# A change to a kernel

A Trainium2 kernel in Tile for eight cores. Each change is traced through the code before it is run; then its result is given, and at the end why.

## The inputs

From the reference program:

~~~python
D_MODEL = 1024
BATCH = 1
SEQ = 256
DEPTH = 2
N_MIXERS = 2
N_A_LAYERS = (DEPTH + 1) // 2
N_B_LAYERS = DEPTH // 2
N_VRES = max(N_B_LAYERS - 1, 0)
D_FF = 2816
CHUNK = 128
D_SGU = 2 * D_MODEL
SGU_GROUPS = 16
SGU_GROUP_DIM = D_SGU // SGU_GROUPS
RWKV_HEAD = 64
RWKV_HEADS = D_MODEL // RWKV_HEAD
DECAY_LORA = 64
AAA_LORA = 64
MV_LORA = 32
GATE_LORA = 160
GN_EPS = 64e-5
LN_EPS = 1e-5
DN_ALPHA = (2 * DEPTH) ** 0.25
DN_BETA = (8 * DEPTH) ** -0.25
kernel_name = "hybrid_sgu_rwkv7_macaron_deepnorm"
_first_inputs = setup_float32
_narrow_inputs = setup_float32
~~~

The reference program's inputs, by name, type and shape, before any split over the cores:

~~~text
x: bfloat16 [1, 256, 1024]
ln_g: bfloat16 [2, 3, 1024]
ln_b: bfloat16 [2, 3, 1024]
ffn_w_in: bfloat16 [2, 2, 1024, 5632]
ffn_w_out: bfloat16 [2, 2, 2816, 1024]
sgu_w_in: bfloat16 [1, 1024, 4096]
sgu_b_in: bfloat16 [1, 4096]
sgu_ln_g: bfloat16 [1, 2048]
sgu_ln_b: bfloat16 [1, 2048]
sgu_w_sp: bfloat16 [1, 16, 128, 128]
sgu_b_sp: bfloat16 [1, 16, 128]
sgu_w_out: bfloat16 [1, 2048, 1024]
rwkv_mu: bfloat16 [1, 6, 1024]
rwkv_w_rkv: bfloat16 [1, 3, 1024, 1024]
rwkv_w0: bfloat16 [1, 1024]
rwkv_w1: bfloat16 [1, 1024, 64]
rwkv_w2: bfloat16 [1, 64, 1024]
rwkv_a0: bfloat16 [1, 1024]
rwkv_a1: bfloat16 [1, 1024, 64]
rwkv_a2: bfloat16 [1, 64, 1024]
rwkv_v0: bfloat16 [0, 1024]
rwkv_v1: bfloat16 [0, 1024, 32]
rwkv_v2: bfloat16 [0, 32, 1024]
rwkv_g1: bfloat16 [1, 1024, 160]
rwkv_g2: bfloat16 [1, 160, 1024]
rwkv_k_k: bfloat16 [1, 1024]
rwkv_k_a: bfloat16 [1, 1024]
rwkv_r_k: bfloat16 [1, 16, 64]
rwkv_gn_g: bfloat16 [1, 1024]
rwkv_gn_b: bfloat16 [1, 1024]
rwkv_w_o: bfloat16 [1, 1024, 1024]
~~~

## The kernel

This version passes the check below. Parts that the changes do not touch are left out, as marked.

~~~python
import numpy as np
import ml_dtypes
from concourse import mybir
import concourse.bass as bass
BF = mybir.dt.bfloat16
F32 = mybir.dt.float32
I32 = mybir.dt.int32
ACT = mybir.ActivationFunctionType
OP = mybir.AluOpType
AX = mybir.AxisListType
ALPHA = 4.0 ** 0.25
LN_EPS = 1e-5
# ... lines 13 to 36 left out
    }
def _constants():
    i = np.arange(128)
    eye = np.eye(128)
# ... lines 41 to 60 stand in the diff
    sb = tc.sbuf_pool(name="persist", bufs=1)
    wk = tc.sbuf_pool(name="work", bufs=2)
    ps = tc.psum_pool(name="psum", bufs=1)
    with sb as P, wk as W, ps as PS:
        _build(tc, nc, ins, out, P, W, PS)
class _Task:
# ... lines 67 to 74 stand in the diff
        self.live.append(task)
        return task
    def rel(self, what):
        self.room[what] += 1
    def run(self):
        while self.live:
            task = min((k for k in self.live if not self._blocked(k)), key=lambda k: k.t)
            if isinstance(task.on, str):
# ... lines 83 to 88 stand in the diff
                task.end = task.t
                self.live.remove(task)
                continue
            if isinstance(got, tuple) and got[0] == "acq":
                task.on = got[1]
            elif isinstance(got, tuple):
                eng, busy, lat = got
                start = max(task.t, self.free.get(eng, 0.0))
                self.free[eng] = start + busy
                task.t = start + busy + lat
            elif isinstance(got, _Task):
                task.on = got
            else:
                task.t = max(task.t, got)
    def _blocked(self, task):
        on = task.on
        if on is None:
            return False
        if isinstance(on, str):
            return self.room[on] == 0
        if on.end is None:
            return True
        task.t, task.on = max(task.t, on.end), None
        return False
def _build(tc, nc, ins, out, P, W, PS):
    V, A, G, T, S = nc.vector, nc.scalar, nc.gpsimd, nc.tensor, nc.sync
    cst = _constants()
    NM = cst.shape[1]
    cdram = nc.inline_tensor(cst.reshape(128, NM * 128), name="consts")
# ... lines 118 to 126 stand in the diff
    w_out = [P.tile([128, 3, 1024], BF, name=f"w_out{f}") for f in range(4)]
    def load_ffn_in(f, n):
        i, j = f // 2, f % 2
        src = ins["ffn_w_in"][i, j].rearrange("(p c) e -> p c e", p=128)
        for cc in range(0, 8, n):
            for g in range(2):
                S.dma_start(out=w_in[f][:, cc:cc + n, g * 352:(g + 1) * 352],
                            in_=src[:, cc:cc + n, bass.ds(pid * 352 + g * 2816, 352)])
    def load_ffn_out(f, eng):
        so = ins["ffn_w_out"][f // 2, f % 2]
# ... lines 137 to 149 stand in the diff
    for g in (1, 0):
        for cc in range(0, 8, 2):
            S.dma_start(out=su_w[:, cc:cc + 2, g * 256:(g + 1) * 256],
                        in_=src[:, cc:cc + 2, bass.ds(pid * 256 + g * 2048, 256)])
    su_bu = P.tile([128, 2], BF, name="su_bu")
    su_bv = P.tile([1, 256], BF, name="su_bv")
    S.dma_start(out=su_bu[:], in_=ins["sgu_b_in"][0:1, bass.ds(pid * 256, 256)].rearrange("o (g p) -> p (o g)", p=128))
# ... lines 157 to 164 stand in the diff
    S.dma_start(out=su_g[:], in_=ins["sgu_ln_g"][:].rearrange("o (g p) -> p (o g)", p=128))
    su_lb = P.tile([128, 2, 128], BF, name="su_lb")
    S.dma_start(out=su_lb[:].rearrange("p a b -> p (a b)"), in_=ins["sgu_ln_b"][0].partition_broadcast(128))
    for k in range(2):
        S.dma_start(out=su_o[:, k], in_=ins["sgu_w_out"][0, k * 128:(k + 1) * 128])
    load_ffn_in(1, 1)
# ... lines 171 to 177 stand in the diff
    l1 = P.tile([128, 8, 288], BF, name="l1")
    S.dma_start(out=l1[:, :, 0:64], in_=ins["rwkv_w1"][0].rearrange("(p c) e -> p c e", p=128))
    S.dma_start(out=l1[:, :, 64:128], in_=ins["rwkv_a1"][0].rearrange("(p c) e -> p c e", p=128))
    S.dma_start(out=l1[:, :, 128:288], in_=ins["rwkv_g1"][0].rearrange("(p c) e -> p c e", p=128))
    mu = P.tile([128, 6, 8], BF, name="mu")
    S.dma_start(out=mu[:], in_=ins["rwkv_mu"][0].rearrange("j (p c) -> p j c", p=128))
    l2 = P.tile([128, 3, 128], BF, name="l2")
    S.dma_start(out=l2[0:64, 0], in_=ins["rwkv_w2"][0])
    S.dma_start(out=l2[64:128, 0], in_=ins["rwkv_a2"][0])
    S.dma_start(out=l2[:, 1], in_=ins["rwkv_g2"][0, 0:128])
    S.dma_start(out=l2[0:32, 2], in_=ins["rwkv_g2"][0, 128:160])
    rv = P.tile([128, 8], BF, name="rv")
    for n, nm in enumerate(["rwkv_w0", "rwkv_a0", "rwkv_k_k", "rwkv_k_a", "rwkv_gn_g", "rwkv_gn_b"]):
        S.dma_start(out=rv[:, n:n + 1], in_=ins[nm][:].rearrange("o (p q) -> p (o q)", p=128))
    S.dma_start(out=rv[:, 6:7], in_=ins["rwkv_r_k"][0].rearrange("h (n q) -> (h n) q", q=1))
    wo = P.tile([128, 1024], BF, name="wo")
    S.dma_start(out=wo[:], in_=ins["rwkv_w_o"][0])
# ... lines 195 to 207 left out
    V.tensor_copy(lngf[:], lng[:])
    V.tensor_copy(lnbf[:], lnb[:])
    xhl = [P.tile([128, 2, 8, 16], BF, name=f"xhl{h}") for h in range(2)]
    def mmt(shape=(128, 512), dt=F32, tag="mm", bufs=4):
# ... lines 212 to 223 stand in the diff
        yield "DVE", 0.13, 0.1
        V.scalar_tensor_tensor(xhl[h][:, 1], src, ALPHA, xhl[h][:, 0], op0=OP.mult, op1=OP.subtract)
        yield "DVE", 0.2, 0.1
    def x_transpose(h):
        yield "acq", "mm"
        pt = mmt((128, 8, 128), BF)
# ... lines 230 to 244 stand in the diff
        t = W.tile(shape, F32, name=tag + "t", tag=tag + "t", bufs=1)
        V.tensor_scalar(out=y[:].bitcast(I32), in0=v[:].bitcast(I32), scalar1=-0.5, scalar2=1597463007.0, op0=OP.mult, op1=OP.add)
        yield "DVE", 0.08, 0.13
        for _ in range(2):
# ... lines 249 to 256 left out
            V.scalar_tensor_tensor(y[:], t[:], 1.5, y[:], op0=OP.add, op1=OP.mult)
# ... lines 258 to 260 left out
    def send(dst, srcap, **kw):
        cc, sems = cc_box
        s = sems.pop()
        inc = cc.remote_dma_broadcast_einops(dst, srcap, remote_sem=s, **kw)
        cc.wait_inc(s, inc, acquire=[dst])
    def reduce_scatter(b, h, po):
        part = W.tile([128, 8, 8, 16], BF, name="part", tag=f"part{h}", bufs=1)
        pv = part[:].rearrange("p s c t -> p c s t")
        V.tensor_copy(pv[:, 0:4], po[0][:].rearrange("p c (s t) -> p c s t", s=8))
        A.copy(pv[:, 4:8], po[1][:].rearrange("p c (s t) -> p c s t", s=8))
# ... lines 271 to 279 stand in the diff
        for n in range(2):
            T.matmul(py, C[:, C_EYE], xhl[h][:, n].rearrange("p c t -> p (c t)"), start=n == 0, stop=False)
        for r in range(8):
            T.matmul(py, C[:, C_QEYE if scaled else C_EYE], recv[b][h][:, r], start=False, stop=r == 7)
        yield "PE", 0.6, 0.2
        yy = W.tile([128, 2, 8, 16], BF, name="yy", tag=f"yy{h}", bufs=1)
        A.activation(yy[:, 1], py3, ACT.Square)
        V.tensor_copy(yy[:, 0], py3)
        yield "DVE", 0.2, 0.15
        for c in range(8):
            T.matmul(pst, C[:, C_MEAN], yy[:, :, c], start=c == 0, stop=c == 7)
        yield "PE", 0.25, 0.25
        m2 = W.tile([128, 16], F32, name="m2", tag=f"m2{h}", bufs=1)
# ... lines 293 to 302 left out
        fill = [lambda: V.tensor_tensor(y[:], py3, bc(mean[:]), op=OP.subtract),
                lambda: V.tensor_tensor(y[:], y[:], gb(lngf[:, b]), op=OP.mult)]
        r = yield from rsqrt(v, [128, 16], f"lr{h}", fill)
        V.tensor_tensor(y[:], y[:], bc(r[:]), op=OP.mult)
        yield "DVE", 0.2, 0.13
        if b < NB - 1:
            V.tensor_tensor(xs[b][h][:], y[:], gb(lnbf[:, b]), op=OP.add)
            yield "DVE", 0.2, 0.1
            send(xg[b][h][:].rearrange("p r c t -> p r (c t)"), xs[b][h][:].rearrange("p c t -> p (c t)"),
                 repeat="R p f -> S p R f")
            def residual():
                V.tensor_tensor(y[:], y[:], gb(lnbf[:, b]), op=OP.add)
# ... lines 315 to 321 stand in the diff
            yield "DVE", 0.2, 0.1
            yield "acq", "mm"
            pf = mmt((16, 8, 128), BF)
            for c in range(8):
                T.transpose(pf[:, c], yb[:, c], C[:, C_EYE])
            yield "PE", 0.6, 0.2
            fv = fin[h][:].rearrange("t (p c) -> t c p", c=8)
            V.tensor_copy(fv[:, 0:4], pf[:, 0:4])
            A.copy(fv[:, 4:8], pf[:, 4:8])
# ... lines 331 to 337 stand in the diff
            yield tasks[0]
        yield "acq", "po"
        po = [PS.tile([128, 4, 128], F32, name=f"po{i}", tag="po", bufs=2) for i in range(2)]
        n = len(acts)
        for k in range(n):
            if tasks:
                yield tasks[k]
            wv = wtiles[k].rearrange("f (p c) -> f c p", c=8)
            for c in range(8):
# ... lines 347 to 369 stand in the diff
                for c in range(8):
# ... lines 371 to 377 stand in the diff
        yield from reduce_scatter(b, h, po)
        yield from ln_gather(b, h, True)
    def contiguous(b, h):
        xc = W.tile([128, 8, 129], BF, name="xc", tag=f"xc{h}", bufs=1)
        src = xg[b - 1][h][:].rearrange("p r c t -> p c r t")
        for cp, lo in ((V.tensor_copy, 0), (A.copy, 4)):
            cp(xc[:, lo:lo + 4, 1:129].rearrange("p c (r t) -> p c r t", t=16), src[:, lo:lo + 4])
# ... lines 385 to 390 left out
    def sgu_prep():
        V.tensor_copy(sug[:], su_g[:])
        V.tensor_copy(subu[:], su_bu[:])
        yield "acq", "mm"
        pt = mmt((128, 2, 128), BF)
        for g in range(2):
            T.transpose(pt[:, g], su_sp[:, g], C[:, C_EYE])
        yield "PE", 0.2, 0.2
        V.tensor_tensor(suWT[:], pt[:], C[:, C_IU].unsqueeze(1).to_broadcast([128, 2, 128]), op=OP.mult)
        M.rel("mm")
        yield "DVE", 0.33, 0.1
        yield "acq", "mm"
        pc = mmt((128, 2, 128))
        for g in range(2):
            T.matmul(pc[:, g], su_lb[:, g], suWT[:, g], start=True, stop=False)
            T.matmul(pc[:, g], ones, su_bsp[:, g], start=False, stop=True)
        yield "PE", 0.3, 0.2
        V.tensor_copy(suc[:], pc[:])
        M.rel("mm")
        yield "DVE", 0.33, 0.1
    def sgu(b, h):
# ... lines 412 to 423 left out
        def stats():
# ... lines 425 to 447 left out
            V.scalar_tensor_tensor(vv[:], ss[:, 1:2], LN_EPS, m2[:], op0=OP.add, op1=OP.subtract)
            yield "DVE", 0.08, 0.13
            r = yield from rsqrt(vv, [128, 1], f"sr{h}")
            V.tensor_scalar(out=vn[:].rearrange("p a b -> p (a b)"), in0=v[:], scalar1=ss[:, 0:1], scalar2=r[:, 0:1],
                            op0=OP.subtract, op1=OP.mult)
            yield "DVE", 0.3, 0.1
        vn = W.tile([128, 2, 128], BF, name="vn", tag=f"vn{h}", bufs=1)
        st = M.spawn(stats(), M.now + 0.2)
        for g in range(2):
            yield "acq", "mm"
            pu = mmt((128, 128))
# ... lines 459 to 465 stand in the diff
            yield "ACT", 0.16, 0.0
        yield st
        um = W.tile([128, 2, 128], BF, name="um", tag=f"um{h}", bufs=1)
        tm = W.tile([128, 2, 128], F32, name="tm", tag=f"tm{h}", bufs=1)
        def mix(g):
            yield "acq", "mm"
            pm = mmt((128, 128))
            T.matmul(pm[:], vn[:, g], suWT[:, g], start=True, stop=True)
            yield "PE", 0.06, 0.2
            V.scalar_tensor_tensor(tm[:, g], pm[:], sug[:, g:g + 1], suc[:, g], op0=OP.mult, op1=OP.add)
            M.rel("mm")
# ... lines 477 to 479 left out
        tasks = [M.spawn(mix(g)) for g in range(2)]
# ... lines 481 to 483 left out
    rvf = P.tile([128, 16], F32, name="rvf")
# ... lines 485 to 489 left out
    def rwkv_prep():
        V.tensor_copy(rvf[:, 0:7], rv[:, 0:7])
        V.tensor_copy(muf[:], mu[:])
        yield "DVE", 0.2, 0.13
        V.tensor_scalar(out=rvf[:, 8:10], in0=rvf[:, 0:2], scalar1=0.5, scalar2=None, op0=OP.mult)
        yield "DVE", 0.1, 0.5
        mcol = lambda j, c: muf[:, j, c:c + 1]
        for j, (lo, hi) in ((3, (0, 64)), (4, (64, 128)), (5, (128, 288))):
            for c in range(8):
                A.mul(lB[:, c, lo:hi], l1[:, c, lo:hi], mcol(j, c))
                yield "ACT", 0.18, 0.35
        for q in range(4):
            V.tensor_tensor(lA[:, 2 * q:2 * q + 2], l1[:, 2 * q:2 * q + 2], lB[:, 2 * q:2 * q + 2], op=OP.subtract)
            yield "DVE", 0.4, 0.4
        for n in (1, 0, 2):
            for c in range(8):
                A.mul(rkB[:, n, c], rk_w[:, n, c], mcol(n, c))
                yield "ACT", 0.18, 0.35
            for q in range(2):
# ... lines 509 to 518 stand in the diff
        else:
            V.tensor_copy(xc[:, :, 0:1], xg[b - 1][0][:, 7, :, 15:16])
        yield "DVE", 0.7, 0.1
        def proj(dst, wA, wB):
# ... lines 523 to 538 stand in the diff
            M.rel("mm")
            yield "ACT", 0.16, 0.1
            yield "acq", "mm"
            pw = mmt((128, 128))
            T.matmul(pw[:], l2[0:64, 0], lw[0:64], start=True, stop=True)
            yield "acq", "mm"
            pa = mmt((128, 128))
            T.matmul(pa[:], l2[64:128, 0], lw[64:128], start=True, stop=True)
            yield "PE", 0.12, 0.2
            A.activation(tw[:], pw[:], ACT.Tanh, bias=rvf[:, 8:9], scale=0.5)
            A.activation(ta[:], pa[:], ACT.Tanh, bias=rvf[:, 9:10], scale=0.5)
            M.rel("mm")
# ... lines 551 to 567 stand in the diff
        yield from proj(pk[:], lambda c: rkA[:, 1, c], lambda c: rkB[:, 1, c])
        kk, q, kf = wt("kk"), wt("q"), wt("kf")
        ks = wt("ks")
        kk2 = wt("kk2", dt=BF)
# ... lines 572 to 582 stand in the diff
            T.matmul(pn[:], C[:, C_HEAD], kk2[:], start=True, stop=True)
            yield "PE", 0.06, 0.2
            V.tensor_scalar(out=q[:], in0=pn[:], scalar1=1e-24, scalar2=None, op0=OP.max)
            M.rel("mm")
            yield "DVE", 0.2, 0.13
            V.reciprocal(q[:], q[:])
            yield "DVE", 0.2, 0.13
# ... lines 590 to 596 stand in the diff
            V.tensor_scalar(out=kf[:], in0=aT[:], scalar1=-1.0, scalar2=rvf[:, 3:4], op0=OP.add, op1=OP.mult)
            yield "DVE", 0.3, 0.1
            V.scalar_tensor_tensor(kf[:], kf[:], 1.0, ks[:], op0=OP.add, op1=OP.mult)
            yield "DVE", 0.2, 0.13
            V.tensor_tensor(kT[:], kf[:], En[:], op=OP.mult)
            yield "DVE", 0.2, 0.1
        t_key = M.spawn(keys(), M.now + 0.2)
        yield "acq", "mm"
        pr = mmt((128, 128))
        yield from proj(pr[:], lambda c: rkA[:, 0, c], lambda c: rkB[:, 0, c])
        rs = wt("rs")
        rkr = wt("rkr", dt=BF)
        def recept():
            A.copy(rs[:], pr[:])
# ... lines 611 to 617 stand in the diff
            yield "DVE", 0.2, 0.1
        t_rec = M.spawn(recept(), M.now + 0.2)
        vN, vT, base = wt("vN", dt=BF), wt("vT", dt=BF), wt("base")
        yield "acq", "mm"
        pvv = mmt((128, 128))
# ... lines 623 to 633 stand in the diff
            yield "ACT", 0.2, 0.1
            yield "acq", "mm"
            ptv = mmt((128, 128), BF)
            T.transpose(ptv[:], vN[:], C[:, C_EYE])
            yield "PE", 0.06, 0.2
            A.copy(vT[:], ptv[:])
            M.rel("mm")
            yield "ACT", 0.2, 0.1
            yield t_rec
            yield "acq", "mm"
            pb = mmt((128, 128))
            T.matmul(pb[:], C[:, C_HEAD], rkr[:], start=True, stop=True)
# ... lines 646 to 653 left out
        def gate():
            for n, (lo, m) in enumerate(((128, 128), (256, 32))):
                yield "acq", "mm"
                pgx = mmt((128, 128))
                yield from proj(pgx[0:m], lambda c: lA[:, c, lo:lo + m], lambda c: lB[:, c, lo:lo + m])
                yield "PE", 0.0, 0.2
                A.activation(sg[0:m, n], pgx[0:m], ACT.Tanh, scale=0.5)
                M.rel("mm")
                yield "ACT", 0.16, 0.1
                V.tensor_scalar(out=sgb[0:m, n], in0=sg[0:m, n], scalar1=0.5, scalar2=0.5, op0=OP.mult, op1=OP.add)
                yield "DVE", 0.2, 0.1
            yield "acq", "mm"
            pgt = mmt((128, 128))
            T.matmul(pgt[:], l2[:, 1], sgb[:, 0], start=True, stop=False)
            T.matmul(pgt[:], l2[0:32, 2], sgb[0:32, 1], start=False, stop=True)
            yield "PE", 0.12, 0.2
# ... lines 670 to 741 stand in the diff
        yield "acq", "mm"
        prh = mmt((128, 2, 64))
        for hd in range(2):
            T.matmul(prh[:, hd], AkT[:, hd], vN[:, sl[hd]], start=True, stop=True)
        yield "PE", 0.1, 0.2
        rhs = wt("rhs", (128, 2, 64), BF)
        if h == 0:
            V.tensor_copy(rhs[:], prh[:])
            M.rel("mm")
            yield "DVE", 0.2, 0.1
        else:
            rs32 = wt("rs32", (128, 2, 64))
            V.tensor_copy(rs32[:], prh[:])
            M.rel("mm")
            yield "DVE", 0.2, 0.1
            for hd in range(2):
                yield "acq", "mm"
                pq = mmt((128, 64))
                T.matmul(pq[:], aqT[sl[hd]], S0b[sl[hd]], start=True, stop=True)
# ... lines 761 to 775 stand in the diff
            T.matmul(py[:, hd], RbT[:, hd], U[:, hd], start=True, stop=False)
            T.matmul(py[:, hd], RkT[:, hd], vN[:, sl[hd]], start=False, stop=True)
        yield "PE", 0.2, 0.2
        Y = wt("Y", (128, 2, 64))
        if h == 1:
            V.tensor_copy(Y[:], py[:])
            M.rel("mm")
            yield "DVE", 0.2, 0.1
            for hd in range(2):
                yield "acq", "mm"
                pq = mmt((128, 64))
                T.matmul(pq[:], rT[sl[hd]], S0b[sl[hd]], start=True, stop=True)
# ... lines 788 to 790 left out
        else:
# ... lines 792 to 794 left out
            def state():
                yield "acq", "mm"
                pbn = mmt((128, 2, 128), BF)
                T.transpose(pbn[:, 0], bT[:], C[:, C_EYE])
                T.transpose(pbn[:, 1], kT[:], C[:, C_EYE])
                yield "PE", 0.15, 0.2
                bkN = wt("bkN", (128, 2, 128), BF)
                A.copy(bkN[:], pbn[:])
                M.rel("mm")
                yield "ACT", 0.3, 0.1
                yield "acq", "mm"
                pS = mmt((128, 64))
                for hd in range(2):
                    T.matmul(pS[sl[hd]], bkN[:, 0, sl[hd]], U[:, hd], start=True, stop=False)
                    T.matmul(pS[sl[hd]], bkN[:, 1, sl[hd]], vN[:, sl[hd]], start=False, stop=True)
                yield "PE", 0.15, 0.2
# ... lines 811 to 817 stand in the diff
        yield "DVE", 0.2, 0.13
        for hd in range(2):
            V.bn_aggr(mv[:, hd], bs[:, hd])
        yield "DVE", 0.2, 0.13
        V.tensor_scalar(out=gv[:], in0=mv[:, :, 1], scalar1=GN_EPS, scalar2=None, op0=OP.add)
        yield "DVE", 0.08, 0.13
        r = yield from rsqrt(gv, [128, 2], f"gr{h}")
        yn = wt("yn", dt=BF)
        for hd in range(2):
            V.tensor_scalar(out=yn[:, sl[hd]], in0=Y[:, hd], scalar1=mv[:, hd, 0:1], scalar2=r[:, hd:hd + 1],
                            op0=OP.subtract, op1=OP.mult)
        yield "DVE", 0.25, 0.1
        yield "acq", "mm"
        pyt = mmt((128, 128), BF)
        T.transpose(pyt[:], yn[:], C[:, C_EYE])
        yield "PE", 0.06, 0.2
        yield t_gate
        o1, oT = wt("o1"), wt("oT", dt=BF)
        V.scalar_tensor_tensor(o1[:], pyt[:], rvf[:, 4:5], base[:], op0=OP.mult, op1=OP.add)
        M.rel("mm")
        yield "DVE", 0.2, 0.13
        V.tensor_tensor(oT[:], o1[:], gT[:], op=OP.mult)
        yield "DVE", 0.2, 0.1
        po = yield from out_proj([wo[:]], [oT[:]])
# ... lines 842 to 850 stand in the diff
        yield from ffn(3, h, 2)
        yield prep[1]
        yield from rwkv(4, h)
        yield from ffn(5, h, 3)
    E = mybir.EngineType
# ... lines 856 to 862 stand in the diff
~~~

## The check

Each version is built for the chip and then run in the instruction-level simulator with its race detector on. The run must end, and the outputs must be finite and agree with the reference within bounds. A version can fail by a data race, a semaphore race, a deadlock, NaN or inf, wrong values, a read of memory that it has not written, or a refusal by the build. The simulator fills memory that was never written with NaN and refuses most reads of bytes that still belong to an earlier tile. Tile gives a tile its slot at its first write; tiles of one tag take their slots in the order in which the code first writes them, while other ready work may be reordered; a deadlock over slots is found when the kernel is built.

## Change 1, to the kernel above

~~~diff
--- before.py
+++ after.py
@@ -41,20 +41,16 @@
     mats = [eye, 0.25 * eye, np.full((128, 128), 1.0 / 1024.0)]
     same_head = (i[:, None] // 64) == (i[None, :] // 64)
     mats.append(same_head)
+    mats.append(i[:, None] <= i[None, :])
     mats.append(i[:, None] < i[None, :])
-    mats.append(i[:, None] <= i[None, :])
-    mats.append(i[:, None] > i[None, :])
-    for lv in range(7):
-        b = 1 << lv
-        t, s = i[:, None], i[None, :]
-        mats.append((t // (2 * b) == s // (2 * b)) & (t % (2 * b) >= b) & (s % (2 * b) < b))
-    hs = np.zeros((128, 128))
-    hs[:, 0] = i < 64
-    hs[:, 1] = i >= 64
-    mats.append(hs)
+    t, s = i[:, None], i[None, :]
+    pair = (t // 2 == s // 2) & (t > s)
+    mats += [pair, pair.T]
+    for b in (2, 8, 32):
+        mats.append((t // (4 * b) == s // (4 * b)) & (t // b > s // b))
     mats.append(np.ones((128, 128)))
     return np.stack([np.asarray(m, np.float32) for m in mats], axis=1).astype(ml_dtypes.bfloat16)
-C_EYE, C_QEYE, C_MEAN, C_HEAD, C_SU, C_IU, C_SL, C_LV, C_HSEL, C_ONES = 0, 1, 2, 3, 4, 5, 6, 7, 14, 15
+C_EYE, C_QEYE, C_MEAN, C_HEAD, C_IU, C_SU, C_L0, C_L0T, C_R, C_ONES = 0, 1, 2, 3, 4, 5, 6, 7, 8, 11
 def kernel(tc, ins, outs):
     nc = tc.nc
     out = outs[0] if len(outs[0].shape) == 2 else outs[0][0]
@@ -67,8 +63,8 @@
     def __init__(self, gen, t):
         self.gen, self.t, self.end, self.on = gen, t, None, None
 class _Merge:
-    def __init__(self):
-        self.live, self.free, self.now = [], {}, 0.0
+    def __init__(self, keep_warm):
+        self.live, self.free, self.now, self.keep_warm = [], {}, 0.0, keep_warm
         self.room = {"mm": 4, "po": 1}
     def spawn(self, gen, t=None):
         task = _Task(gen, self.now if t is None else t)
@@ -83,6 +79,10 @@
                 self.room[task.on] -= 1
                 task.t, task.on = max(task.t, self.now), None
             self.now = task.t
+            idle = int((self.now - self.free.get("PE", 0.7)) / 0.06)
+            if idle > 0:
+                self.keep_warm(idle)
+                self.free["PE"] = self.free.get("PE", 0.7) + 0.06 * idle
             try:
                 got = next(task.gen)
             except StopIteration:
@@ -118,9 +118,11 @@
     x_in = ins["x"][0]
     xin = [W.tile([128, 1024], BF, name="xin", tag="xc") for h in range(2)]
     C = P.tile([128, NM, 128], BF, name="C")
+    S.dma_start(out=C[:, 0], in_=cdram[:, 0:128])
     A.dma_start(out=xin[0][:], in_=x_in[0:128, :])
-    S.dma_start(out=C[:, 0:3].rearrange("p a b -> p (a b)"), in_=cdram[:, 0:3 * 128])
     A.dma_start(out=xin[1][:], in_=x_in[128:256, :])
+    zeros = P.tile([128, 128], BF, name="zeros")
+    G.memset(zeros[:], 0.0)
     pid = S.partition_id()
     dpid = V.partition_id()
     w_in = [P.tile([128, 8, 704], BF, name=f"w_in{f}") for f in range(4)]
@@ -137,13 +139,14 @@
         for k in range(2):
             eng.dma_start(out=w_out[f][:, k], in_=so[k * 128:(k + 1) * 128])
         eng.dma_start(out=w_out[f][0:96, 2], in_=so[256:352])
-    load_ffn_in(0, 4)
+    load_ffn_in(0, 2)
+    load_ffn_out(0, S)
+    S.dma_start(out=C[:, 1:3].rearrange("p a b -> p (a b)"), in_=cdram[:, 128:3 * 128])
     lng = P.tile([128, 6, 8], BF, name="lng")
     lnb = P.tile([128, 6, 8], BF, name="lnb")
     for i in range(2):
-        A.dma_start(out=lng[:, 3 * i:3 * i + 3], in_=ins["ln_g"][i].rearrange("j (p c) -> p j c", p=128))
-        A.dma_start(out=lnb[:, 3 * i:3 * i + 3], in_=ins["ln_b"][i].rearrange("j (p c) -> p j c", p=128))
-    load_ffn_out(0, A)
+        S.dma_start(out=lng[:, 3 * i:3 * i + 3], in_=ins["ln_g"][i].rearrange("j (p c) -> p j c", p=128))
+        S.dma_start(out=lnb[:, 3 * i:3 * i + 3], in_=ins["ln_b"][i].rearrange("j (p c) -> p j c", p=128))
     su_w = P.tile([128, 8, 512], BF, name="su_w")
     su_o = P.tile([128, 2, 1024], BF, name="su_o")
     src = ins["sgu_w_in"][0].rearrange("(p c) e -> p c e", p=128)
@@ -157,8 +160,8 @@
     S.dma_start(out=su_bv[:], in_=ins["sgu_b_in"][0:1, bass.ds(pid * 256 + 2048, 256)])
     su_sp = P.tile([128, 2, 128], BF, name="su_sp")
     S.dma_start(out=su_sp[:], in_=ins["sgu_w_sp"][0].rearrange("g t s -> t g s"))
-    S.dma_start(out=C[:, 3:7].rearrange("p a b -> p (a b)"), in_=cdram[:, 3 * 128:7 * 128])
-    S.dma_start(out=C[:, 14:NM].rearrange("p a b -> p (a b)"), in_=cdram[:, 14 * 128:NM * 128])
+    S.dma_start(out=C[:, 3:5].rearrange("p a b -> p (a b)"), in_=cdram[:, 3 * 128:5 * 128])
+    S.dma_start(out=C[:, C_ONES], in_=cdram[:, C_ONES * 128:(C_ONES + 1) * 128])
     su_bsp = P.tile([1, 2, 128], BF, name="su_bsp")
     S.dma_start(out=su_bsp[:], in_=ins["sgu_b_sp"][:])
     su_g = P.tile([128, 2], BF, name="su_g")
@@ -171,7 +174,7 @@
     load_ffn_out(1, S)
     load_ffn_in(2, 1)
     load_ffn_out(2, S)
-    S.dma_start(out=C[:, 7:14].rearrange("p a b -> p (a b)"), in_=cdram[:, 7 * 128:14 * 128])
+    S.dma_start(out=C[:, 5:C_ONES].rearrange("p a b -> p (a b)"), in_=cdram[:, 5 * 128:C_ONES * 128])
     rk_w = P.tile([128, 3, 8, 128], BF, name="rk_w")
     for n in (1, 0, 2):
         S.dma_start(out=rk_w[:, n], in_=ins["rwkv_w_rkv"][0, n].rearrange("(p c) e -> p c e", p=128))
@@ -212,12 +215,15 @@
         return PS.tile(list(shape), dt, name=tag, tag=tag, bufs=bufs)
     def mmt(shape=(128, 512), dt=F32, tag="mm", bufs=4):
         return PS.tile(list(shape), dt, name=tag, tag=tag, bufs=bufs)
-    xT0 = [W.tile([128, 8, 128], BF, name="xT0", tag=f"part{h}", bufs=1) for h in range(2)]
+    xT0 = W.tile([128, 8, 256], BF, name="xT0", tag="xT0", bufs=1)
     def xap(b, h, c):
-        if b == 0:
-            return xT0[h][:, c]
         return xg[b - 1][h][:, :, c]
-    M = _Merge()
+    lnps = [PS.tile([128, 512], F32, name=f"ln{h}", tag=f"ln{h}", bufs=1) for h in range(2)]
+    T.matmul(lnps[0][:, 256:384], zeros[:], zeros[:], start=True, stop=False, skip_group_check=True)
+    def keep_warm(n):
+        for _ in range(n):
+            T.matmul(lnps[0][:, 256:384], zeros[:], zeros[:], start=False, stop=False, skip_group_check=True)
+    M = _Merge(keep_warm)
     eb = C[:, C_EYE].unsqueeze(1).to_broadcast([128, 2, 128])
     def split_residual(h, src):
         V.tensor_scalar(out=xhl[h][:, 0], in0=src, scalar1=ALPHA, scalar2=None, op0=OP.mult)
@@ -230,15 +236,18 @@
         xv = xin[h][:].rearrange("t (p c) -> t c p", c=8)
         for c in range(8):
             T.transpose(pt[:, c], xv[:, c], C[:, C_EYE])
-        yield "PE", 1.0, 0.2
-        V.tensor_copy(xT0[h][:, 0:4], pt[:, 0:4])
-        A.copy(xT0[h][:, 4:8], pt[:, 4:8])
+        yield "PE", 0.5, 0.2
+        xh = xT0[:, :, h * 128:(h + 1) * 128]
+        V.tensor_copy(xh[:, 0:4], pt[:, 0:4])
+        A.copy(xh[:, 4:8], pt[:, 4:8])
         M.rel("mm")
         yield "DVE", 0.6, 0.1
-        own = W.tile([128, 8, 16], F32, name="own", tag=f"y{h}", bufs=1)
-        V.tensor_copy(own[:], xT0[h][:, :, bass.ds(dpid * 16, 16)])
-        yield "DVE", 0.2, 0.1
-        yield from split_residual(h, own[:])
+        def residual():
+            own = W.tile([128, 8, 16], F32, name="own", tag=f"y{h}", bufs=1)
+            V.tensor_copy(own[:], xh[:, :, bass.ds(dpid * 16, 16)])
+            yield "DVE", 0.2, 0.1
+            yield from split_residual(h, own[:])
+        M.spawn(residual())
     def rsqrt(v, shape, tag, fill=()):
         fill = list(fill)
         y = W.tile(shape, F32, name=tag + "y", tag=tag + "y", bufs=1)
@@ -271,9 +280,9 @@
         M.rel("po")
         yield "DVE", 0.6, 0.1
         send(recv[b][h][:], part[:].rearrange("p s c t -> p s (c t)"), rearrange="R p S f -> S p R f")
-        yield "Pool", 0.05, 1.6
+        yield "Pool", 0.05, 1.75
     def ln_gather(b, h, scaled):
-        pl = PS.tile([128, 160], F32, name="pl", tag="ln", bufs=2)
+        pl = lnps[h]
         py = pl[:, 0:128]
         py3 = py.rearrange("p (c t) -> p c t", t=16)
         pst = pl[:, 128:160].rearrange("p (s t) -> p s t", t=16)
@@ -315,7 +324,7 @@
                 yield "DVE", 0.2, 0.13
                 yield from split_residual(h, y[:])
             M.spawn(residual())
-            yield "Pool", 0.05, 1.6
+            yield "Pool", 0.05, 1.75
         else:
             yb = W.tile([128, 8, 16], BF, name="yb", tag=f"yb{h}", bufs=1)
             V.tensor_tensor(yb[:], y[:], gb(lnbf[:, b]), op=OP.add)
@@ -331,7 +340,7 @@
             M.rel("mm")
             yield "DVE", 0.6, 0.1
             send(fout[h][:], fin[h][:], repeat="R t f -> S (R t) f")
-            yield "Pool", 0.05, 1.6
+            yield "Pool", 0.05, 1.75
             S.dma_start(out=out[h * 128:(h + 1) * 128, :], in_=fout[h][:])
     def out_proj(wtiles, acts, tasks=None):
         if tasks:
@@ -347,23 +356,44 @@
                 T.matmul(po[c // 4][:, c % 4], wv[:, c], acts[k], start=k == 0 and c % 4 == 0, stop=k == n - 1,
                          skip_group_check=True)
                 if c % 4 == 3:
-                    yield "PE", 0.25, 0.0
+                    yield "PE", 0.26, 0.0
         yield "PE", 0.0, 0.2
         return po
     FT = [(0, 128), (128, 128), (256, 96)]
-    def ffn(b, h, f):
+    def ffn_first():
+        yield 2.9
+        for h in range(2):
+            yield M.spawn(x_transpose(h))
+        pg = []
+        for k in range(3):
+            yield "acq", "mm"
+            pg.append(mmt((128, 2, 256)))
+        for c in range(8):
+            yield 5.1 + 0.5 * c
+            for k, (o, m) in enumerate(FT):
+                for g in range(2):
+                    T.matmul(pg[k][0:m, g], w_in[0][:, c, g * 352 + o:g * 352 + o + m], xT0[:, c],
+                             start=c == 0 and g == 0, stop=c == 7, skip_group_check=True)
+            yield "PE", 0.7, 0.0
+        yield M.now + 0.2
+        for h in range(2):
+            M.spawn(half(h, [p[:, :, h * 128:(h + 1) * 128] for p in pg]))
+    def ffn(b, h, f, ready=None):
         hT = W.tile([128, 3, 128], BF, name="hT", tag=f"hT{h}", bufs=1)
         def act(k, m, pg):
-            th = W.tile([128, 128], F32, name="th", tag=f"th{h}", bufs=2)
+            th = W.tile([128, 128], F32, name="th", tag=f"th{h}", bufs=3)
             A.activation(th[0:m], pg[0:m, 0], ACT.Tanh, scale=0.5)
             yield "ACT", 0.16, 0.15
             V.scalar_tensor_tensor(th[0:m], th[0:m], 1.0, pg[0:m, 0], op0=OP.add, op1=OP.mult)
             yield "DVE", 0.2, 0.13
             V.tensor_tensor(hT[0:m, k], th[0:m], pg[0:m, 1], op=OP.mult)
-            M.rel("mm")
+            if not ready or h == 1:
+                M.rel("mm")
             yield "DVE", 0.2, 0.1
         tasks = []
-        for k, (o, m) in enumerate(FT):
+        if ready:
+            tasks = [M.spawn(act(k, m, ready[k])) for k, (o, m) in enumerate(FT)]
+        for k, (o, m) in enumerate([] if ready else FT):
             yield "acq", "mm"
             pg = mmt((128, 2, 128))
             for g in range(2):
@@ -371,7 +401,7 @@
                     T.matmul(pg[0:m, g], w_in[f][:, c, g * 352 + o:g * 352 + o + m], xap(b, h, c),
                              start=c == 0, stop=c == 7)
                     if c % 4 == 3:
-                        yield "PE", 0.25, 0.0
+                        yield "PE", 0.26, 0.0
             tasks.append(M.spawn(act(k, m, pg), M.now + 0.2))
         po = yield from out_proj([w_out[f][0:m, k] for k, (o, m) in enumerate(FT)],
                                  [hT[0:m, k] for k, (o, m) in enumerate(FT)], tasks)
@@ -459,7 +489,7 @@
             for c in range(8):
                 T.matmul(pu[:], su_w[:, c, g * 128:(g + 1) * 128], xap(b, h, c), start=c == 0, stop=c == 7)
                 if c % 4 == 3:
-                    yield "PE", 0.25, 0.0
+                    yield "PE", 0.26, 0.0
             yield "PE", 0.0, 0.2
             A.activation(uT[:, g], pu[:], ACT.Gelu, bias=subu[:, g:g + 1])
             M.rel("mm")
@@ -509,10 +539,15 @@
                 V.tensor_tensor(rkA[:, n, 4 * q:4 * q + 4], rk_w[:, n, 4 * q:4 * q + 4], rkB[:, n, 4 * q:4 * q + 4], op=OP.subtract)
                 yield "DVE", 0.4, 0.4
     S0 = P.tile([128, 64], F32, name="S0")
-    state_task = []
+    spare = {}
+    state_done = _Task(None, 0.0)
     def rwkv(b, h):
         def wt(nm, shape=(128, 128), dt=F32):
-            return W.tile(list(shape), dt, name=nm, tag=f"{nm}{h}", bufs=2 if nm in ("X", "XT") else 1)
+            if tuple(shape) == (128, 2, 128) and dt == BF:
+                at = spare.setdefault((h, nm), sum(k[0] == h for k in spare)) * 256
+                flat = w_in[h][:].rearrange("p c e -> p (c e)")
+                return flat[:, at:at + 256].rearrange("p (a b) -> p a b", a=2)
+            return W.tile(list(shape), dt, name=nm, tag=f"{nm}{h}", bufs=1)
         xc = contiguous(b, h)
         if h == 0:
             V.memset(xc[:, :, 0:1], 0.0)
@@ -523,16 +558,17 @@
             for c in range(8):
                 T.matmul(dst, wA(c), xap(b, h, c), start=c == 0, stop=False)
                 if c % 4 == 3:
-                    yield "PE", 0.25, 0.0
+                    yield "PE", 0.26, 0.0
             for c in range(8):
                 T.matmul(dst, wB(c), xc[:, c, 0:128], start=False, stop=c == 7)
                 if c % 4 == 3:
-                    yield "PE", 0.25, 0.0
+                    yield "PE", 0.26, 0.0
         yield "acq", "mm"
         pl = mmt((128, 128))
         yield from proj(pl[:], lambda c: lA[:, c, 0:128], lambda c: lB[:, c, 0:128])
-        lw, tw, ta, ld, aT, L, Lx = (wt(n) if n != "lw" else wt(n, dt=BF) for n in ("lw", "tw", "ta", "ld", "aT", "L", "Lx"))
-        cm, Ep, En, Ex = wt("cm", (128, 2)), wt("Ep"), wt("En"), wt("Ex")
+        lw, tw, ta, ld, aT = (wt(n) if n != "lw" else wt(n, dt=BF) for n in ("lw", "tw", "ta", "ld", "aT"))
+        LL, EE, En, cm = wt("LL", (128, 129)), wt("EE", (128, 129)), wt("En"), wt("cm", (128, 1))
+        L, Ep, Ex = LL[:, 1:129], EE[:, 1:129], EE[:, 0:128]
         def decay():
             A.activation(lw[0:64], pl[0:64], ACT.Tanh)
             V.tensor_copy(lw[64:128], pl[64:128])
@@ -551,17 +587,16 @@
             M.rel("mm")
             yield "ACT", 0.4, 0.0
             V.tensor_scalar(out=ld[:], in0=tw[:], scalar1=-0.5 * EXPMH, scalar2=-0.5 * EXPMH, op0=OP.mult, op1=OP.add)
+            V.memset(LL[:, 0:1], 0.0)
             yield "DVE", 0.2, 0.13
-            V.tensor_tensor_scan(L[:], C[:, C_ONES], ld[:], 0.0, op0=OP.mult, op1=OP.add)
-            V.tensor_scalar(out=aT[:], in0=ta[:], scalar1=0.5, scalar2=0.5, op0=OP.mult, op1=OP.add)
-            yield "DVE", 0.5, 0.1
-            V.tensor_scalar(out=cm[:, 0:1], in0=L[:, 63:64], scalar1=-1.0, scalar2=None, op0=OP.mult)
-            V.tensor_tensor(Lx[:], L[:], ld[:], op=OP.subtract)
-            A.activation(En[:], L[:], ACT.Exp, bias=L[:, 63:64], scale=-1.0)
+            V.tensor_tensor_scan(L, C[:, C_ONES], ld[:], 0.0, op0=OP.mult, op1=OP.add)
+            yield "DVE", 0.3, 0.1
+            V.tensor_scalar(out=cm[:, 0:1], in0=LL[:, 64:65], scalar1=-1.0, scalar2=None, op0=OP.mult)
+            A.activation(En[:], L, ACT.Exp, bias=LL[:, 64:65], scale=-1.0)
             yield "ACT", 0.2, 0.0
-            A.activation(Ex[:], Lx[:], ACT.Exp, bias=cm[:, 0:1])
-            A.activation(Ep[:], L[:], ACT.Exp, bias=cm[:, 0:1])
-            yield "ACT", 0.4, 0.1
+            A.activation(EE[:], LL[:], ACT.Exp, bias=cm[:, 0:1])
+            G.tensor_scalar(out=aT[:], in0=ta[:], scalar1=0.5, scalar2=0.5, op0=OP.mult, op1=OP.add)
+            yield "ACT", 0.2, 0.1
         t_dec = M.spawn(decay(), M.now + 0.2)
         yield "acq", "mm"
         pk = mmt((128, 128))
@@ -572,11 +607,10 @@
         aqT, bT, kT, rT = (wt(f"tl{n}", dt=BF) for n in range(4))
         tmp, tmpb = wt("tmpa"), wt("tmpb")
         def keys():
+            A.activation(kk2[:], pk[:], ACT.Square, scale=rvf[:, 2:3])
+            A.copy(ks[:], pk[:])
             V.tensor_scalar(out=kk[:], in0=pk[:], scalar1=rvf[:, 2:3], scalar2=None, op0=OP.mult)
-            A.copy(ks[:], pk[:])
-            M.rel("mm")
-            yield "DVE", 0.2, 0.13
-            A.activation(kk2[:], kk[:], ACT.Square)
+            M.rel("mm")
             yield "ACT", 0.16, 0.1
             yield "acq", "mm"
             pn = mmt((128, 128))
@@ -590,7 +624,7 @@
             V.scalar_tensor_tensor(tmp[:], kk[:], -1.0, q[:], op0=OP.mult, op1=OP.mult)
             yield "DVE", 0.2, 0.13
             yield t_dec
-            V.tensor_tensor(aqT[:], tmp[:], Ex[:], op=OP.mult)
+            V.tensor_tensor(aqT[:], tmp[:], Ex, op=OP.mult)
             V.tensor_tensor(tmpb[:], kk[:], aT[:], op=OP.mult)
             yield "DVE", 0.3, 0.1
             V.tensor_tensor(bT[:], tmpb[:], En[:], op=OP.mult)
@@ -611,7 +645,7 @@
             M.rel("mm")
             yield "ACT", 0.16, 0.1
             yield t_dec
-            V.tensor_tensor(rT[:], rs[:], Ep[:], op=OP.mult)
+            V.tensor_tensor(rT[:], rs[:], Ep, op=OP.mult)
             yield "DVE", 0.2, 0.1
             yield t_key
             V.scalar_tensor_tensor(rkr[:], rs[:], rvf[:, 6:7], kf[:], op0=OP.mult, op1=OP.mult)
@@ -623,11 +657,11 @@
         for c in range(8):
             T.matmul(pvv[:], xc[:, c, 1:129], rkA[:, 2, c], start=c == 0, stop=False)
             if c % 4 == 3:
-                yield "PE", 0.25, 0.0
+                yield "PE", 0.26, 0.0
         for c in range(8):
             T.matmul(pvv[:], xc[:, c, 0:128], rkB[:, 2, c], start=False, stop=c == 7)
             if c % 4 == 3:
-                yield "PE", 0.25, 0.0
+                yield "PE", 0.26, 0.0
         def values():
             A.copy(vN[:], pvv[:])
             M.rel("mm")
@@ -670,72 +704,80 @@
             A.copy(gT[:], pgt[:])
             M.rel("mm")
             yield "ACT", 0.2, 0.1
-        NT, AkT, RbT, RkT, X, XT = (wt(n, (128, 2, 128), BF) for n in ("NT", "AkT", "RbT", "RkT", "X", "XT"))
+        AkT, RbT, RkT, X0, X0T, O1, O2, O3 = (wt(n, (128, 2, 128), BF) for n in ("AkT", "RbT", "RkT", "X0", "X0T", "O1", "O2", "O3"))
         sl = [slice(0, 64), slice(64, 128)]
         bc2 = lambda m: C[:, m].unsqueeze(1).to_broadcast([128, 2, 128])
-        def score(dst, lhs, rhs, m):
-            for hd in range(2):
-                yield "acq", "mm"
-                pz = mmt((128, 128))
-                T.matmul(pz[:], lhs[sl[hd]], rhs[sl[hd]], start=True, stop=True)
-                yield "PE", 0.06, 0.2
-                V.tensor_tensor(dst[:, hd], pz[:], C[:, m], op=OP.mult)
-                M.rel("mm")
-                yield "DVE", 0.2, 0.0
-        yield t_key
-        yield from score(X, aqT, bT, C_LV)
-        yield from score(NT, bT, aqT, C_SU)
-        t_gate = M.spawn(gate())
-        yield "acq", "mm"
-        pz = mmt((128, 2, 128), BF)
-        for hd in range(2):
-            T.transpose(pz[:, hd], X[:, hd], C[:, C_EYE])
-        yield "PE", 0.12, 0.2
-        V.tensor_tensor(X[:], X[:], eb, op=OP.add)
-        V.tensor_tensor(XT[:], pz[:], eb, op=OP.add)
-        M.rel("mm")
-        yield "DVE", 0.6, 0.1
-        def rest():
-            yield from score(AkT, kT, aqT, C_SU)
-            yield t_rec
-            yield from score(RbT, bT, rT, C_IU)
-            yield from score(RkT, kT, rT, C_IU)
-        t_rest = M.spawn(rest())
-        for lv in range(1, 7):
+        toggle = [0]
+        def evac(dst, src, cost=0.3):
+            toggle[0] ^= 1
+            if toggle[0]:
+                A.copy(dst, src)
+            else:
+                V.tensor_copy(dst, src)
+            return "ACT" if toggle[0] else "DVE", cost, 0.1
+        def score(lhs, rhs, *dsts):
             yield "acq", "mm"
             pz = mmt((128, 2, 128))
             for hd in range(2):
-                T.matmul(pz[:, hd], NT[:, hd], X[:, hd], start=True, stop=True)
+                T.matmul(pz[:, hd], lhs[sl[hd]], rhs[sl[hd]], start=True, stop=True)
             yield "PE", 0.12, 0.2
-            Z = wt("Z", (128, 2, 128), BF)
-            V.tensor_tensor(Z[:], pz[:], bc2(C_LV + lv), op=OP.mult)
-            M.rel("mm")
-            yield "DVE", 0.33, 0.1
-            yield "acq", "mm"
-            pxt = mmt((128, 2, 128))
-            Xn, XTn = wt("X", (128, 2, 128), BF), wt("XT", (128, 2, 128), BF)
-            if lv < 6:
-                yield "acq", "mm"
-                px = mmt((128, 2, 128))
-                for hd in range(2):
-                    T.matmul(px[:, hd], XT[:, hd], Z[:, hd], start=True, stop=False)
-                    T.matmul(px[:, hd], C[:, C_EYE], X[:, hd], start=False, stop=True)
-                A.copy(Xn[:], px[:])
-                M.rel("mm")
+            for dst, m in dsts:
+                V.tensor_tensor(dst[:], pz[:], bc2(m), op=OP.mult)
+                yield "DVE", 0.33, 0.0
+            M.rel("mm")
+        yield t_key
+        yield from score(aqT, bT, (X0, C_L0), (O1, C_R), (O2, C_R + 1), (O3, C_R + 2))
+        yield from score(bT, aqT, (X0T, C_L0T))
+        V.tensor_tensor(X0[:], X0[:], eb, op=OP.add)
+        yield "DVE", 0.2, 0.0
+        V.tensor_tensor(X0T[:], X0T[:], eb, op=OP.add)
+        yield "DVE", 0.2, 0.1
+        t_gate = M.spawn(gate())
+        def rest():
+            yield from score(kT, aqT, (AkT, C_SU))
+            yield t_rec
+            yield from score(bT, rT, (RbT, C_IU))
+            yield from score(kT, rT, (RkT, C_IU))
+        t_rest = M.spawn(rest())
+        def product(nm, *terms):
+            dst = wt(nm, (128, 2, 128), BF)
+            yield "acq", "mm"
+            pz = mmt((128, 2, 128))
             for hd in range(2):
-                T.matmul(pxt[:, hd], Z[:, hd], XT[:, hd], start=True, stop=True)
-            yield "PE", 0.36, 0.2
-            V.tensor_tensor(XTn[:], pxt[:], XT[:], op=OP.add)
-            M.rel("mm")
-            yield "DVE", 0.33, 0.1
-            X, XT = Xn, XTn
+                for n, (lhs, rhs) in enumerate(terms):
+                    T.matmul(pz[:, hd], lhs if lhs is eye else lhs[:, hd], rhs[:, hd],
+                             start=n == 0, stop=n == len(terms) - 1)
+            yield "PE", 0.13 * len(terms), 0.2
+            yield evac(dst[:], pz[:])
+            M.rel("mm")
+            prods[nm] = dst
+        eye = C[:, C_EYE]
+        prods = {}
+        X, XT = X0, X0T
+        for lv, O in enumerate((O1, O2, O3)):
+            ts = [M.spawn(product("M", (XT, O))), M.spawn(product("MT", (O, XT)))]
+            for t in ts:
+                yield t
+            Mm, MT = prods["M"], prods["MT"]
+            ts = [M.spawn(product("M2T", (Mm, MT)))]
+            if lv < 2:
+                ts += [M.spawn(product("Y", (MT, X), (eye, X))), M.spawn(product("YT", (X, MT), (eye, XT)))]
+            for t in ts:
+                yield t
+            M2T = prods["M2T"]
+            if lv < 2:
+                Y, YT = prods["Y"], prods["YT"]
+                ts = [M.spawn(product(f"X{lv}n", (M2T, Y), (eye, Y))), M.spawn(product(f"XT{lv}n", (Y, M2T), (eye, YT)))]
+                for t in ts:
+                    yield t
+                X, XT = prods[f"X{lv}n"], prods[f"XT{lv}n"]
         yield t_rest
         yield t_val
         if h == 1:
-            yield state_task[0]
+            yield state_done
             S0b = wt("S0b", (128, 64), BF)
             ec = wt("ec", (128, 1))
-            A.activation(ec[:], L[:, 63:64], ACT.Exp)
+            A.activation(ec[:], LL[:, 64:65], ACT.Exp)
             yield "ACT", 0.1, 0.1
             V.tensor_scalar(out=S0b[:], in0=S0[:], scalar1=ec[:, 0:1], scalar2=None, op0=OP.mult)
             yield "DVE", 0.1, 0.1
@@ -761,15 +803,22 @@
                 V.tensor_tensor(rhs[:, hd], rs32[:, hd], pq[:], op=OP.add)
                 M.rel("mm")
             yield "DVE", 0.5, 0.1
-        yield "acq", "mm"
-        pu = mmt((128, 2, 64))
-        for hd in range(2):
-            T.matmul(pu[:, hd], XT[:, hd], rhs[:, hd], start=True, stop=True)
-        yield "PE", 0.1, 0.2
-        U = wt("U", (128, 2, 64), BF)
-        V.tensor_copy(U[:], pu[:])
-        M.rel("mm")
-        yield "DVE", 0.2, 0.1
+        def apply(nm, lhs, src, ident):
+            yield "acq", "mm"
+            pu = mmt((128, 2, 64))
+            for hd in range(2):
+                T.matmul(pu[:, hd], lhs[:, hd], src[:, hd], start=True, stop=not ident)
+                if ident:
+                    T.matmul(pu[:, hd], eye, src[:, hd], start=False, stop=True)
+            yield "PE", 0.14, 0.2
+            dst = wt(nm, (128, 2, 64), BF)
+            V.tensor_copy(dst[:], pu[:])
+            M.rel("mm")
+            yield "DVE", 0.2, 0.1
+            return dst
+        t1 = yield from apply("t1", XT, rhs, False)
+        t2 = yield from apply("t2", MT, t1, True)
+        U = yield from apply("U", M2T, t2, True)
         yield "acq", "mm"
         py = mmt((128, 2, 64))
         for hd in range(2):
@@ -811,7 +860,8 @@
                 V.tensor_scalar(out=S0[:], in0=pS[:], scalar1=Ep[:, 127:128], scalar2=None, op0=OP.mult)
                 M.rel("mm")
                 yield "DVE", 0.15, 0.1
-            state_task.append(M.spawn(state()))
+                state_done.end = M.now
+            M.spawn(state())
         mv, bs, gv = wt("gmv", (128, 2, 2)), wt("gbs", (128, 2, 6)), wt("gv", (128, 2))
         for hd in range(2):
             V.bn_stats(bs[:, hd], Y[:, hd])
@@ -842,9 +892,8 @@
         yield from reduce_scatter(b, h, po)
         yield from ln_gather(b, h, False)
     prep = []
-    def half(h):
-        yield from x_transpose(h)
-        yield from ffn(0, h, 0)
+    def half(h, ready):
+        yield from ffn(0, h, 0, ready)
         yield prep[0]
         yield from sgu(1, h)
         yield from ffn(2, h, 1)
@@ -856,7 +905,6 @@
     with tc.collective(replica_groups=GROUPS, shared_outs=shared, sems=2 * (2 * NB + 1)) as cc:
         cc_box.extend([cc, list(cc.sems)])
         with tc.manual_schedule(engines={E.PE, E.Activation, E.DVE, E.Pool}):
-            prep.extend([M.spawn(sgu_prep(), 11.0), M.spawn(rwkv_prep(), 30.0)])
-            M.spawn(half(0), 0.0)
-            M.spawn(half(1), 1.0)
+            prep.extend([M.spawn(sgu_prep(), 15.0), M.spawn(rwkv_prep(), 30.0)])
+            M.spawn(ffn_first(), 0.0)
             M.run()
~~~

### Trace

1. The diff, in order.
- Constants: seven level masks become `pair`, `pair.T` and three masks; indices 0 to 11.
- `_Merge` calls `keep_warm(idle)` for modelled idle time on PE.
- DMAs: `C` arrives in other pieces, loads move between queues, new tile `zeros`.
- `xT0` becomes one [128, 8, 256] tile; `lnps[h]` are two fixed PSUM tiles, also written by `keep_warm`.
- `x_transpose` spawns its residual; `ffn_first` does both halves' first projection in three [128, 2, 256] PSUM tiles; `act` releases "mm" only for h == 1; `th` has bufs=3.
- `state_done` replaces `state_task`; `wt` places bf16 (128, 2, 128) tensors inside `w_in[h]`.
- Decay uses `LL`, `EE` of 129 columns; `aT` moves to GpSimd; `kk2` comes from `pk`.
- `score` uses one PSUM tile for both heads; the inverse becomes `product` and three `apply` calls.

2. Constants. The list holds eye, quarter eye, mean, head (0 to 3), `<=` (4), `<` (5), pair (6), pair.T (7), three masks (8 to 10) and ones (11). This matches `C_IU, C_SU, C_L0, C_L0T, C_R, C_ONES = 4, 5, 6, 7, 8, 11`. The DMAs write 0, 1:3, 3:5, 11 and 5:11, so all twelve slices have a writer. Closed.

3. PSUM space. Tag "mm" has 4 bufs, "po" 2, `ln0` and `ln1` one each: 8 banks. An `mmt((128, 2, 256))` is 2 * 256 * 4 = 2048 bytes, exactly one bank.

4. Can `keep_warm` spoil `py` or `pst` in `lnps[0]`? It writes columns 256:384, while `py` is 0:128 and `pst` 128:160. Its `start=False` clears nothing and sets bits only on its own columns. When `py` starts and clears the bank's bits, the next filler overwrites zeros with zeros. No line reads 256:384. The DVE and ACT reads of `py3` share a tensor and bank with the filler, and such a pair of different engines is serialized by the framework. Closed.

5. `ffn_first`, c = 0: g = 0 carries start and clears the bits over the bank; g = 1 has start=False, finds them clear and overwrites. At c = 1 to 7 both add. With m = 96, three quadrants are cleared and the same three written. Tokens: each `x_transpose` returns its own, then three are taken of four. `act` for h = 0 is spawned first at the same modelled time, so its ACT and DVE steps are emitted ahead of the h = 1 step that runs `M.rel("mm")`. Three acquires meet three releases.

6. Does the scratch in `w_in[h]` fit, and is it free? Names of that shape: AkT, RbT, RkT, X0, X0T, O1, O2, O3 (8); M, MT, M2T, Y, YT, X0n, XT0n, X1n, XT1n (9); bkN for h = 0 (1). That is 18 * 256 = 4608 of 8 * 704 = 5632 elements; the declarations of the gate's `sgb` are left out, and one more slot would make 4864. `w_in[0]` serves layer 0 and `w_in[1]` layer 2; rwkv is layer 4, and half 1's `xc` reads `xg[b - 1][0]`, which half 0 produces after layer 2. Reuse within the tile is tracked as reads and writes of `w_in[h]`. Closed.

7. Inverse loop. lv = 0: M, MT, then M2T, Y, YT, then X0n, XT0n, each group awaited before the next overwrites a name. lv = 1 is alike. lv = 2 leaves only M, MT and M2T, and the final `apply` calls use XT of lv 1 with MT and M2T of lv 2. Every read has an earlier writer.

8. Decay. `LL[:, 0:1]` is memset, the scan fills 1:129, and `EE` is written over 129 columns in one activation. `L[:, 63]` is `LL[:, 64]`. `G.tensor_scalar` touches only SBUF tensors `ta` and `aT`, which suits an engine barred from PSUM. `state_done.end` is set after the write of `S0` has been emitted, and half 1 blocks until then.

9. `score`. The removed body took `mmt((128, 128))` inside `for hd`, one PSUM tile per head. The new one is `pz = mmt((128, 2, 128))` followed by, for each hd, `T.matmul(pz[:, hd], lhs[sl[hd]], rhs[sl[hd]], start=True, stop=True)`. Is it safe for both heads to share the bank?
- hd = 0: operands on partitions 0 to 63, so K = 64 at array rows 0 to 63; output is all 128 partitions, columns 0:128.
- hd = 1: operands on partitions 64 to 127, rows 64 to 127; output is all 128 partitions, columns 128:256.
- The tile takes 2 * 128 * 4 = 1024 bytes, so both outputs lie in one bank and all four quadrants.
These are two row tiles. Disjoint columns do not help: the Trainium skill's PSUM page says different row tiles may not access one bank at the same time, that software must keep them apart, and that such writes in one bank and quadrant raise a collision.

10. Does anything order the two matmuls? No wait stands between them: the yield `"PE", 0.12, 0.2` follows both, and it feeds only the model that orders emission. Two TensorE instructions get queue order alone from the framework, which is enough except across row tiles. The Trainium skill's TensorE page describes matmuls on different row groups running concurrently, starting about 4 ns apart, with completion in program order; ordered completion does not keep their writes apart in time. The suspicion stands.

11. Do other places share the pattern? `product`, `apply`, `prh` and `py` of `rwkv` contract over all 128 partitions. `pS` uses different output partitions, hence column tiles. `pw` and `pa`, and the `pq` pairs, take separate tiles. `pgt` mixes K = 128 with K = 32, and the full-height matmul occupies the same rows. So the fault is in `score`: five calls per half (two direct, three in `rest`).

12. Weighing. No missing writer, slot cycle or illegal operand was found before `score`. The adjacent pair of row-tiled writes to one bank occurs on every schedule, first at `score(aqT, bT, ...)` in half 0. Wrong sums could also follow, but the unordered pair is met first. The forecast is a PSUM bank conflict between two TensorE writes, reported as a race.

Verdict before the run: it fails with a data race (chance of passing: 10 in 100).

### Result

The version failed with a data race.

~~~text
concourse.bass_interp.WorkerRaceCondition: Worker process crashed during simulation: 2 (exit code 1), 3 (exit code 1), 4 (exit code 1), 5 (exit code 1), 6 (exit code 1), 7 (exit code 1), 8 (exit code 1)
Worker 2 raised bass_rust.PsumBankConflict: PSUM bank conflict (core 1): PE WRITE(mm_2180) and the earlier PE WRITE(mm_2180) both use PSUM bank 2, partitions 0-31, and nothing orders them: the earlier instruction is PE instruction #2510 and engine PE is only synchronized with PE instructions through #2438. PSUM collision: two Tensor Engine matmuls from different row tiles (stationary operands at SBUF partitions 0 and 64, tiling mode 64x128) write the same PSUM bank quadrant (partitions 0-127 and 0-127) without ordering. The PE array runs different row tiles of one tiling mode concurrently; on  [cut]
Prior Instruction I-2181 :  PE Matmult wait:S[DVE_88]>=266 out=[dt.float32@mm_2180_set:[[256, 128], [1, 128]]] in=[dt.bfloat16@tl1_2051_set:[[128, 64], [1, 128]], dt.bfloat16@tl0_2050_set:[[128, 64], [1, 128]]] start_tensor_calc=True stop_tensor_calc=True tile_size=(64, 128) tile_position=(0, 0) ldweights=False  layer=timed_kernel
Current Instruction I-2182 :  PE Matmult out=[dt.float32@mm_2180_set+128:[[256, 128], [1, 128]]] in=[dt.bfloat16@tl1_2051_set+8192:[[128, 64], [1, 128]], dt.bfloat16@tl0_2050_set+8192:[[128, 64], [1, 128]]] start_tensor_calc=True stop_tensor_calc=True tile_size=(64, 128) tile_position=(64, 0) ldweights=False  update:S[PE_88]+=10 layer=timed_kernel
Prior Instruction Traceback:
File "kernel.py", line 61, in kernel
_build(tc, nc, ins, out, P, W, PS)
File "kernel.py", line 910, in _build
M.run()
File "kernel.py", line 87, in run
got = next(task.gen)
File "kernel.py", line 902, in half
~~~

## Trying a fix

Steps 9 and 10 found this fault. The message's I-2181 and I-2182 are the `hd` 0 and 1 matmuls of `score`, on `tl1` and `tl0` (`bT`, `aqT`), at tile positions (0, 0) and (64, 0), both writing `mm_2180`; PE is synchronized only through #2438, before #2510.

~~~diff
--- before.py
+++ after.py
@@ -717,13 +717,13 @@
             return "ACT" if toggle[0] else "DVE", cost, 0.1
         def score(lhs, rhs, *dsts):
-            yield "acq", "mm"
-            pz = mmt((128, 2, 128))
             for hd in range(2):
-                T.matmul(pz[:, hd], lhs[sl[hd]], rhs[sl[hd]], start=True, stop=True)
-            yield "PE", 0.12, 0.2
-            for dst, m in dsts:
-                V.tensor_tensor(dst[:], pz[:], bc2(m), op=OP.mult)
-                yield "DVE", 0.33, 0.0
-            M.rel("mm")
+                yield "acq", "mm"
+                pz = mmt((128, 128))
+                T.matmul(pz[:], lhs[sl[hd]], rhs[sl[hd]], start=True, stop=True)
+                yield "PE", 0.06, 0.2
+                for dst, m in dsts:
+                    V.tensor_tensor(dst[:, hd], pz[:], C[:, m], op=OP.mult)
+                    yield "DVE", 0.2, 0.0
+                M.rel("mm")
         yield t_key
         yield from score(aqT, bT, (X0, C_L0), (O1, C_R), (O2, C_R + 1), (O3, C_R + 2))
~~~

Each head now has its own one-bank tile, so the two row tiles never write one bank without the earlier tile's DVE reads between them. All five calls go through `score`. A call holds one "mm" token at a time, so it adds no hold-and-wait, and PSUM stays at 8 banks. The modelled times shift the emission order slightly. The main risk is a second fault in the later, so far unreached inverse, or in the scratch inside `w_in[h]`. Chance of passing: 80 in 100.

The patched version passed the check.

The pass confirms the cause and that no second fault lay behind it in the simulator; the patched version was not run on a chip. The patch cures the fault: each head's matmul has its own `mmt((128, 128))`. Given up are the tile shared by both heads and the masking of both heads in one instruction, so the masks take 16 Vector instructions per half instead of 8. The several masks per score stay.

## Why change 1 failed

The rule that decides the case stands in the message and on the Trainium skill's PSUM page: different row tiles may not access one bank at the same time, and software must keep them apart. Before the change, `mmt((128, 128))` inside `for hd` protected these lines, since two live tiles never share a bank.

A chip run is expected to go wrong too: the skill page records error 1004 for such writes at four or more fp32 columns per matmul, and 128 are written here. No chip run of this kernel is shown.

The trace in hindsight. The forecast of the trace was right: steps 9 and 10 hold and decide the case. Two statements of step 1 are too wide. It says that `act` releases "mm" only for h == 1, but `if not ready or h == 1` withholds the release only for half 0 of the first layer, which is the case that step 5 counts. It also says that both `lnps[h]` tiles are written by `keep_warm`, but `keep_warm` writes `lnps[0]` alone, which is the tile that step 4 treats. Step 6 rests on left-out declarations (`sgb`), as it says. The first result settles none of steps 2 to 8 beyond its stop. The pass of the patched version supports the inverse, the `w_in[h]` scratch and the "mm" counts of step 5 in the simulator, since the patch leaves those lines alone; the "mm" acquires and releases inside `score` it does change.

To carry over. When per-head PSUM tiles are merged into one, check the start partitions of the matmul operands: heads at partitions 0 and 64 are different row tiles, and in one tiling mode, without a wait or an explicit drain between them, they may not write the same bank and quadrant, even in disjoint columns.
